# A change to a kernel

A Trainium2 kernel in raw Bass. Each change is traced through the code before it is run; then its result is given, and at the end why.

## The inputs

From the reference program:

~~~python
D_MODEL = 1024
BATCH = 1
SEQ = 256
DEPTH = 2
CTX_LEN = 256
GRID_W = 64
ROPE_BASE = 10000.0
NORM_EPS = 1e-6
LN_EPS = 1e-5
NEG_INF = -1e30
N_MOD = 9
FFN_RES = 0.5
D_FF = 2816
A_HEADS = 8
A_KV_HEADS = 2
A_HEAD_DIM = 64
A_WINDOW = 128
A_BLOCK = 128
B_CH = 512
B_KERNEL = 31
A_Q_W = A_HEADS * A_HEAD_DIM
A_KV_W = A_KV_HEADS * A_HEAD_DIM
AB_IN_W = A_Q_W + 2 * A_KV_W + 2 * B_CH
AB_OUT_W = A_Q_W + B_CH
C_HEADS = 8
C_Q_LORA = 256
C_KV_LORA = 256
C_NOPE = 128
C_ROPE = 64
C_V = 128
C_BLOCK = 128
kernel_name = "hybrid_prefix_dit_macaron_block"
_drawn_inputs = setup_inputs
def setup_inputs(seed: int = 0) -> dict:
    key = jax.random.key(seed)
    ks = jax.random.split(key, 32)
    f32 = jnp.float32
    n_even = (DEPTH + 1) // 2
    n_odd = DEPTH // 2
    def w(k, shape, fan_in, gain=1.0):
        return jax.random.normal(k, shape, f32) * (gain * fan_in ** -0.5)
    def ones_noise(k, shape):
        return 1.0 + 0.02 * jax.random.normal(k, shape, f32)
    def small(k, shape):
        return 0.02 * jax.random.normal(k, shape, f32)
    return {
        "x": jax.random.normal(ks[0], (BATCH, SEQ, D_MODEL), f32),
        "c": jax.random.normal(ks[1], (BATCH, D_MODEL), f32),
        "ctx": jax.random.normal(ks[2], (BATCH, CTX_LEN, D_MODEL), f32),
        "c_ctx": jax.random.normal(ks[3], (D_MODEL,), f32),
        "w_mod": w(ks[4], (DEPTH, D_MODEL, N_MOD * D_MODEL), D_MODEL, 0.5),
        "b_mod": small(ks[5], (DEPTH, N_MOD * D_MODEL)),
        "g_norm": ones_noise(ks[6], (DEPTH, 3, D_MODEL)),
        "ffn_w_in": w(ks[7], (DEPTH, 2, D_MODEL, 2 * D_FF), D_MODEL),
        "ffn_w_out": w(ks[8], (DEPTH, 2, D_FF, D_MODEL), D_FF),
        "ab_w_in": w(ks[9], (n_even, D_MODEL, AB_IN_W), D_MODEL),
        "a_sink": 0.5 * jax.random.normal(ks[10], (n_even, A_HEADS), f32),
        "b_w_dw": w(ks[11], (n_even, B_KERNEL, B_CH), B_KERNEL),
        "b_b_dw": small(ks[12], (n_even, B_CH)),
        "b_ln_g": ones_noise(ks[13], (n_even, B_CH)),
        "b_ln_b": small(ks[14], (n_even, B_CH)),
        "ab_w_out": w(ks[15], (n_even, AB_OUT_W, D_MODEL), AB_OUT_W),
        "c_w_dq": w(ks[16], (n_odd, D_MODEL, C_Q_LORA), D_MODEL),
        "c_g_q": ones_noise(ks[17], (n_odd, C_Q_LORA)),
        "c_w_uq": w(ks[18], (n_odd, C_Q_LORA, C_HEADS * (C_NOPE + C_ROPE)), C_Q_LORA),
        "c_w_dkv": w(ks[19], (n_odd, D_MODEL, C_KV_LORA + C_ROPE), D_MODEL),
        "c_g_kv": ones_noise(ks[20], (n_odd, C_KV_LORA)),
        "c_w_uk": w(ks[21], (n_odd, C_KV_LORA, C_HEADS * C_NOPE), C_KV_LORA),
        "c_w_uv": w(ks[22], (n_odd, C_KV_LORA, C_HEADS * C_V), C_KV_LORA),
        "c_w_o": w(ks[23], (n_odd, C_HEADS * C_V, D_MODEL), C_HEADS * C_V),
        "g_final": ones_noise(ks[24], (D_MODEL,)),
    }
def setup_inputs(seed=0):
    import zlib
    import numpy as np
    out = dict(_drawn_inputs(seed))
    spreads = {}
    factors = {'b_mod': 2.697,
     'g_norm': 8.0,
     'a_sink': 8.0,
     'b_b_dw': 28.725,
     'b_ln_g': 37.213,
     'b_ln_b': 41.964,
     'c_g_q': 8.0,
     'c_g_kv': 22.354,
     'g_final': 23.341}
    for name, (base, spread) in spreads.items():
        noise = np.random.default_rng([zlib.crc32(name.encode()), seed]).standard_normal(out[name].shape)
        drawn = base * np.exp(spread * noise) if base else spread * noise
        out[name] = __import__('jax').numpy.asarray(drawn.astype(out[name].dtype))
    for name, factor in factors.items():
        out[name] = (out[name] * factor).astype(out[name].dtype)
    return out
~~~

## The kernel

This version passes the check below. Parts that the changes do not touch are left out, as marked.

~~~python
from contextlib import ExitStack
import numpy as np
import concourse.bass as bass
from concourse import mybir
P = 128
D = 1024
DT = D // P
LAT, CTX = 256, 256
TOK = LAT + CTX
D_FF = 2816
GROUPS = (8, 8, 6)
SLAB = 2048
HALF = SLAB // 2
# ... lines 14 to 45 left out
FAST_BASE = {}
_n = 0
for _s, _groups in enumerate(FAST):
    for _g in _groups:
        FAST_BASE[_s, _g] = _n
        _n += GROUPS[_g]
QUARTER = SLAB // 4
# ... lines 53 to 58 stand in the diff
SPLIT = ("ab", "ffn1", "ffn2", "mla")
NORM_BASE, CALL = {}, {}
_n = _c = 0
for _name in NORMS:
# ... lines 63 to 85 left out
def build(nc, tokens, cond, gain, cond_cols, vecs, consts, wmod, wstream, out):
    F32, F32R, I32 = mybir.dt.float32, mybir.dt.float32r, mybir.dt.int32
    ALU, ACT, AX = mybir.AluOpType, mybir.ActivationFunctionType, mybir.AxisListType
    ds = bass.ds
    with ExitStack() as ctx:
        def sb(name, shape, dt=F32, where=ctx):
            return where.enter_context(nc.sbuf_tensor(name, shape, dt))
        def sem(name):
            return ctx.enter_context(nc.semaphore(name))
# ... lines 95 to 99 left out
        raw = sb("raw", [P, 2, SLAB])
        w_hi = sb("w_hi", [P, 2, SLAB], F32R)
        w_lo = sb("w_lo", [P, 2, SLAB], F32R)
# ... lines 103 to 145 left out
        with ExitStack() as fast:
            t_hi = sb("t_hi", [P, 4, 4, LAT], F32R, where=fast)
            t_lo = sb("t_lo", [P, 4, 4, LAT], F32R, where=fast)
            extra = sb("extra", [P, 2, 3 * QUARTER], where=fast)
# ... lines 150 to 173 left out
        gate_copy1, neg_u2, neg_u3, gate2 = sq[:, 0, 0:LAT], sq[:, 0, LAT:TOK], sq[:, 1, 0:LAT], sq[:, 1, LAT:TOK]
        up_sum = ss[:, 0]
        gate_row = gate_rows[:, 0:D]
        gain_row, result = mring[:, 0], mring[:, 1:3]
        raws = (raw[:, 0], raw[:, 1], spare[:])
# ... lines 179 to 183 left out
        sil, prod = work[:, 0:2], work[:, 2:4]
# ... lines 185 to 193 left out
        ps = [ctx.enter_context(nc.psum_tensor(f"ps{i}", [P, 512], F32)) for i in range(8)]
# ... lines 195 to 197 left out
        KV_BANK = 7
        AB_S_BANK, AB_O_BANK, LN_BANK = (0, 1), 2, 3
        GLU_BANKS = ((4, 5), (6, 7), (4, 5), (4, 5))
# ... lines 201 to 207 stand in the diff
        in_small = sem("in_small")
        raw_loaded = [sem(f"raw_loaded{i}") for i in range(3)]
        hi_ready = sem("hi_ready")
# ... lines 211 to 232 left out
        pair_free = sem("pair_free")
        sil_ready = sem("sil_ready")
# ... lines 235 to 244 left out
        out_free = [sem(f"out_free{i}") for i in range(2)]
# ... lines 246 to 286 left out
        stat_ready = sem("stat_ready")
        lat_copy = sem("lat_copy")
        y_ready = [sem(f"y_ready{i}") for i in range(2)]
# ... lines 290 to 296 stand in the diff
        part_hi = sem("part_hi")
        part_lo = sem("part_lo")
        prod_done = sem("prod_done")
        first_copied = sem("first_copied")
        combined = sem("combined")
# ... lines 302 to 318 left out
        FIRST_QUERY, SECOND_QUERY = slice(0, HALF), slice(HALF, SLAB)
# ... lines 320 to 347 left out
        def part_source(part, p):
            return (extra[:, p, 2 * QUARTER:3 * QUARTER], extra[:, p, 0:2 * QUARTER], raw[:, p, 0:2 * QUARTER],
                    raw[:, p, 2 * QUARTER:SLAB])[part]
        def value_at(i, factor, const):
            return const if i is None else i * factor + const
# ... lines 353 to 377 left out
        for i, parts in enumerate(MLA_STEPS):
            for t, (kind, n) in enumerate(parts):
# ... lines 380 to 383 left out
                elif kind == "q" and n >= 4:
                    even, odd = q_hi[:, n], q_lo[:, n]
# ... lines 386 to 432 left out
        def _(sp):
            def slab(w, slot, wait=None):
                if wait is not None:
                    sp.wait_ge(lo_ready, wait)
                sp.dma_start(raw[:, slot], wstream[ds(w, 1)].rearrange("a p n -> p (a n)")) \
                  .then_inc(raw_loaded[slot], 16)
            def mod_tile(n, slot, wait=None):
                if wait is not None:
                    sp.wait_ge(mod_dots, wait)
                sp.dma_start(mring[:, slot], wmod[ds(n, 1)].rearrange("a p n -> p (a n)")) \
                  .then_inc(mod_loaded[slot], 16)
            sp.dma_start(ccol[:], cond_cols).then_inc(in_cond, 16)
            for n in range(4):
                k = slice(2 * n, 2 * (n + 1))
                sp.dma_start(xT[:, k], tokens[:, k]).then_inc(in_tok[n], 16)
            sp.dma_start(cst[:], consts).then_inc(in_small, 16)
            sp.dma_start(vec[:], vecs).then_inc(in_small, 16)
# ... lines 450 to 453 left out
            sp.dma_start(cb[:], cond.partition_broadcast(P)).then_inc(in_rows, 16)
# ... lines 455 to 461 left out
            def both(w0, n0, turns):
                with sp.Fori(0, turns) as i:
# ... lines 464 to 476 left out
            n0 += 2 * MOD_STEPS
            for j in range(4):
                mod_tile(n0 + j, j, n0 + j - 3)
# ... lines 480 to 492 stand in the diff
                        quarter_loads(i + (w0 + j), (w0 + j) % 2, i + (w0 + j - 1))
            w1 = W_FFN2 + 6
            for g, size in enumerate(GROUPS):
                if g in FAST[2]:
                    if g == FAST[2][0]:
                        sp.wait_ge(mod_dots, 2 * MODT)
# ... lines 499 to 505 left out
            with sp.Fori(w1, W_FFN3 + 1, 2) as w:
                for j in range(2):
                    slab(w + j, (w1 + j) % 2, w + (j - 1))
            def last_slab(r, i=0):
                sp.dma_start(raws[last_place(r)], wstream[ds(i + (W_FFN3 + r), 1)].rearrange("a p n -> p (a n)")) \
                  .then_inc(raw_loaded[last_place(r)], 16)
            sp.wait_ge(lo_ready, W_FFN3 + 1)
            last_slab(2)
            sp.dma_start(gain_row, gain.partition_broadcast(P).rearrange("p a n -> p (a n)")).then_inc(in_gain, 16)
            with sp.Fori(0, (LAST_SLABS - 3) // 6) as i:
                for j in range(6):
                    sp.wait_ge(lo_ready, i * 6 + (W_FFN3 + j + 1))
                    last_slab(3 + j, i * 6)
            for n, (b, h) in enumerate(((0, 1), (0, 0), (1, 1), (1, 0))):
                sp.wait_ge(y_ready[h], b + 1)
                sp.dma_start(out[b * P:(b + 1) * P, h * D // 2:(h + 1) * D // 2],
                             result[:, b, h * D // 2:(h + 1) * D // 2]).then_inc(stored, 16)
            sp.wait_ge(stored, 16 * 4)
        @block.gpsimd
        def _(pool):
# ... lines 526 to 532 left out
            def split_lo(w, slot):
                pool.wait_ge(hi_ready, w + 1)
                pool.tensor_tensor(w_lo[:, slot], raw[:, slot], w_hi[:, slot].bitcast(F32),
                                   ALU.subtract).then_inc(lo_ready, 1)
# ... lines 537 to 549 left out
            def out_low(p):
                n = P * len(AB_UNITS[2 * p][1])
                pool.wait_ge(ot_hi, p + 1)
                pool.tensor_tensor(ab_out(h_lo, p), onorm[:, p % 2, 0:n], ab_out(h_hi, p).bitcast(F32),
                                   ALU.subtract).then_inc(ot_lo, 1)
# ... lines 555 to 559 left out
            for i in range(len(AB_UNITS) + 6):
                if i >= 7 and i % 2:
                    out_low((i - 7) // 2)
                if i == 5:
                    pool.wait_ge(y_hi_ready, 1)
                    pool.tensor_tensor(y_lo[:], ypad[:, 2], y_hi[:].bitcast(F32), ALU.subtract).then_inc(y_lo_ready, 1)
                if i == 8:
                    slot = Q23 % 2
                    pool.wait_ge(hi_ready, Q23 + 1)
                    pool.tensor_tensor(w_lo[:, slot, FIRST_QUERY], raw[:, slot, FIRST_QUERY],
                                       w_hi[:, slot, FIRST_QUERY].bitcast(F32), ALU.subtract).then_inc(query_lo, 1)
                if i == 11:
                    slot = Q23 % 2
                    pool.wait_ge(query_hi, 1)
                    pool.tensor_tensor(w_lo[:, slot, SECOND_QUERY], raw[:, slot, SECOND_QUERY],
                                       w_hi[:, slot, SECOND_QUERY].bitcast(F32), ALU.subtract).then_inc(lo_ready, 1)
# ... lines 576 to 578 left out
                    add_taps(at, at + ADDS_AT[i])
                    at += ADDS_AT[i]
                if i == LN_UNIT:
                    pool.wait_ge(ln_sum, 1)
# ... lines 583 to 595 stand in the diff
            for s, groups in enumerate(FAST):
                for g in groups:
                    w = FFN_W[s] + sum(size + 4 for size in GROUPS[:g])
                    for j in range(GROUPS[g]):
                        weight_sums(FAST_BASE[s, g] + j, w + j)
# ... lines 601 to 609 left out
        def _(act):
            def split_hi(w, slot, base, i=None):
                value = 16 * (base // 2 + 1)
                act.wait_ge(raw_loaded[slot], value if i is None else i * 16 + value)
                act.activation(w_hi[:, slot], raw[:, slot], ACT.Copy).then_inc(hi_ready, 1)
# ... lines 615 to 630 left out
            def both_tail(name, w, b):
                for j in range(2):
                    act.wait_ge(slab_done, w + j + 1)
                    split_hi(w + j + 2, (w + j) % 2, w + j + 2)
                    for t in range(2):
                        act.wait_ge(out_free[t], b + j + 3)
# ... lines 637 to 643 left out
                for t in range(2):
                    act.wait_ge(out_free[t], b + 5)
# ... lines 646 to 649 left out
                for t in range(2):
                    act.wait_ge(out_free[t], b + 6)
                    square(name, 4, xT[:, 6 + t, half(1)], ss[:, 1, half(t)])
                modulated(name, 1)
            def lat_tail(name, w, b):
                for j in range(4):
# ... lines 656 to 658 left out
                    for t in range(2):
                        act.wait_ge(out_free[t], b + j + 3)
                        square(name, 2 * j, xT[:, 2 * j + t, half(0)], sq[:, t, half(0)])
                if w + 5 < N_SLABS:
                    act.wait_ge(slab_done, w + 4)
                    split_hi(w + 5, (w + 1) % 2, w + 5)
# ... lines 665 to 675 stand in the diff
                   .then_inc(hi_ready if part == 3 else part_hi, 1)
            def fast_step(w, f, n, q, i=None, ahead=True):
                p = n % 2
                act.wait_ge(prod_done, value_at(i, N_PROD, N_PROD * n + 1))
                act.activation(gate_copy1, ps[GATE1_BANK[p]][:, 0:LAT], ACT.Copy).then_inc(first_copied, 1)
                if ahead:
                    part_high(0, n + 1, w + 1, 1 - p, i)
                    act.wait_ge(prod_done, value_at(i, N_PROD, N_PROD * n + 3))
                    part_high(1, n + 1, w + 1, 1 - p, i)
                    act.wait_ge(prod_done, value_at(i, N_PROD, N_PROD * n + 5))
                    part_high(2, n + 1, w + 1, 1 - p, i)
                else:
                    act.wait_ge(prod_done, N_PROD * n + 4)
# ... lines 689 to 701 stand in the diff
            def fast_group(w, f, n, size):
                with act.Fori(0, size - 3, 2) as i:
                    for j in range(2):
# ... lines 705 to 707 left out
            def plain_outs(s, g, w, b):
                if g + 1 not in FAST[s]:
                    with act.Fori(0, 3, 2) as i:
                        for j in range(2):
                            act.wait_ge(slab_done, i + (w + j + 1))
                            act.wait_ge(raw_loaded[(w + j) % 2], i * 8 + 16 * ((w + j + 2) // 2 + 1))
                            act.activation(w_hi[:, (w + j) % 2], raw[:, (w + j) % 2],
# ... lines 715 to 724 left out
                n = FAST_BASE[s, g + 1]
# ... lines 726 to 734 left out
            def ffn(s, nt, tail):
                w, f, b = FFN_W[s], s * FFN_STEPS, B_FFN[s]
                for g, size in enumerate(GROUPS):
                    if g in FAST[s]:
                        fast_group(w, f, FAST_BASE[s, g], size)
# ... lines 740 to 745 left out
                    with act.Fori(0, size - 1, 2) as i:
                        for j in range(2):
                            act.wait_ge(slab_done, i + (w + j + 1))
                            act.activation(sil[:, (f + j) % 2, 0:nt], ps[2 * ((f + j) % 2)][:, 0:nt],
                                           ACT.Silu).then_inc(sil_ready, 1)
                            act.wait_ge(pair_free, i + (f + j + 3))
                            act.activation(h_hi[:, ds(i + j, 1), 0:nt].rearrange("p a n -> p (a n)"),
                                           prod[:, (f + j) % 2, 0:nt], ACT.Copy).then_inc(hhi_ready, 1)
                            act.wait_ge(raw_loaded[(w + j) % 2], i * 8 + 16 * ((w + j + 2) // 2 + 1))
                            act.activation(w_hi[:, (w + j) % 2], raw[:, (w + j) % 2],
# ... lines 756 to 805 left out
            act.activation(cpad[:, :, 0:2], ccol[:], ACT.Silu).then_inc(cond_ready, 1)
# ... lines 807 to 822 left out
            act.activation(cb[:], cb[:], ACT.Silu).then_inc(cond_ready, 1)
# ... lines 824 to 1018 left out
            def last_hidden(f, r, i=None):
# ... lines 1020 to 1022 left out
                act.wait_ge(pair_free, k0(f0 + f + 3))
# ... lines 1024 to 1051 left out
        def _(dve):
# ... lines 1053 to 1064 left out
            def mod_store(n, done):
                dve.wait_ge(mod_dots, done)
                dve.tensor_copy(modc[:, :, ds(n, 4)], stage[:]).then_inc(mod_cols, 4)
# ... lines 1068 to 1085 left out
            def add_square(name, n, sq_part, sum_part):
                dve.wait_ge(sq_ready, SUM_BASE[name] + n + 1)
                dve.wait_ge(ss_sum, SUM_BASE[name] + n)
                dve.tensor_tensor(sum_part, sum_part, sq_part, ALU.add).then_inc(ss_sum, 1)
# ... lines 1090 to 1122 left out
            def norm_apply(name, bank, tiles, nt, src, dst_hi, dst_lo):
                base = NORM_BASE[name]
                dve.wait_ge(rstd_bc, CALL[name] + 1)
                for k in range(tiles + 1):
# ... lines 1127 to 1129 left out
                    if k >= 1:
                        e = k - 1
                        dve.wait_ge(nhi_ready, base + e + 1)
                        dve.tensor_tensor(dst_lo(e), full[:, e % 2, 0:nt], dst_hi(e).bitcast(F32),
                                          ALU.subtract).then_inc(normed, 1)
# ... lines 1135 to 1142 left out
            def low_tiles(name, v):
                s, base = SUB[name], NORM_BASE[name] + v * DT
                for k in range(DT):
                    dve.wait_ge(nhi_ready, base + k + 1)
                    dve.scalar_tensor_tensor(out=a_lo[:, k, half(v)], in0=scaled[:, k], scalar=shift[:, s, v, k:k + 1],
                                             in1=a_hi[:, k, half(v)].bitcast(F32),
                                             op0=ALU.add, op1=ALU.subtract).then_inc(normed, 1)
# ... lines 1150 to 1153 left out
            def both_tail(s, name, w, b):
                def bank(j, t):
                    return ps[OUTB + 2 * (j % 2) + t]
                for j in range(2):
                    for t in range(2):
                        dve.wait_ge(*((slab_done, w + j + 1) if t else (tile0_done, b + j + 1)))
                        residual(s, 2 * j + t, 0, bank(j, t))
                        residual(s, 2 * j + t, 1, bank(j, t)).then_inc(out_free[t], 1)
# ... lines 1162 to 1174 left out
                residual(s, 4, 1, bank(2, 0)).then_inc(out_free[0], 1)
                rsqrt(CALL[name], ps[HALF_BANK[0]][:, 0:2], 0, 1.0 / D, NORM_EPS)
                dve.wait_ge(slab_done, w + 3)
                residual(s, 5, 1, bank(2, 1)).then_inc(out_free[1], 1)
                scale_tiles(name, 0, CALL[name], ps[HALF_BANK[0]][:, 0:LAT])
                low_tiles(name, 0)
                for t in range(2):
                    dve.wait_ge(*((slab_done, w + 4) if t else (tile0_done, b + 4)))
                    residual(s, 6 + t, 1, bank(3, t)).then_inc(out_free[t], 1)
# ... lines 1184 to 1207 left out
            def out_tiles(s, b, w, j, nt, i=None):
                k = (lambda x: x) if i is None else (lambda x: i + x)
                for t in range(2):
# ... lines 1211 to 1213 left out
                    for v in range(nt // LAT):
# ... lines 1215 to 1217 left out
                        else:
                            x, g = xT[:, ds(m, 1), c].rearrange("p a n -> p (a n)"), gate[:, s, v, ds(m, 1)]
                        last = dve.scalar_tensor_tensor(out=x, in0=bank[:, c], scalar=g, in1=x,
                                                        op0=ALU.mult, op1=ALU.add)
                    last.then_inc(out_free[t], 1)
            def split_lo(w, slot, i=None):
                dve.wait_ge(hi_ready, w + 1 if i is None else i + (w + 1))
                dve.tensor_tensor(w_lo[:, slot], raw[:, slot], w_hi[:, slot].bitcast(F32),
                                  ALU.subtract).then_inc(lo_ready, 1)
            def part_low(part, n, w, p, i=None):
                if part == 3:
                    dve.wait_ge(hi_ready, value_at(i, 1, w + 1))
                else:
                    dve.wait_ge(part_hi, value_at(i, 3, 3 * n + part + 1))
                dve.tensor_tensor(ring_lo[:, RING[part]], part_source(part, p), ring_hi[:, RING[part]].bitcast(F32),
                                  ALU.subtract).then_inc(lo_ready if part == 3 else part_lo, 1)
            def hidden_low(f, p, q, i=None):
                dve.wait_ge(hhi_ready, value_at(i, 1, f + 1))
                if i is None:
                    hi, lo = h_hi[:, q], h_lo[:, q]
                else:
                    hi, lo = (x[:, ds(i + q, 1)].rearrange("p a n -> p (a n)") for x in (h_hi, h_lo))
                dve.tensor_tensor(lo, prod[:, p], hi.bitcast(F32), ALU.subtract).then_inc(hid_ready, 1)
            def fast_step(w, f, n, q, i=None, ahead=True, behind=True):
                p = n % 2
                def product(k):
# ... lines 1244 to 1251 stand in the diff
                if behind:
                    hidden_low(f - 1, 1 - p, q - 1, i)
                product(3)
# ... lines 1255 to 1280 stand in the diff
                with dve.Fori(0, size - 5, 2) as i:
                    for j in range(2, 4):
                        fast_step(w + j, f + j, n + j, j, i)
# ... lines 1284 to 1287 left out
            def token_sums(j):
                p0, p1, p2, p3 = (part_view(x) for x in t_parts)
                if j == 0:
# ... lines 1291 to 1294 left out
                    dve.tensor_tensor(p0, p0, p1, ALU.subtract).then_inc(t_sum, 1)
                else:
                    dve.tensor_tensor(p1, p3, p1, ALU.subtract).then_inc(t_sum, 1)
# ... lines 1298 to 1301 left out
                    dve.tensor_tensor(p2, p3, p2, ALU.subtract).then_inc(t_sum, 1)
            def token_lows():
                for c in range(4):
                    dve.wait_ge(t_high, c + 1)
                    k = T_ORDER[c]
                    dve.tensor_tensor(t_lo[:, k].rearrange("p k n -> p (k n)"), t_parts[T_PLACE[c]],
                                      t_hi[:, k].rearrange("p k n -> p (k n)").bitcast(F32),
                                      ALU.subtract).then_inc(t_low, 1)
            def ffn(s, nt, tail, n0=0, finals=()):
# ... lines 1311 to 1317 left out
                for g, size in enumerate(GROUPS):
                    if g in FAST[s]:
                        fast_group(w, f, FAST_BASE[s, g], size)
# ... lines 1321 to 1323 left out
                    for q0, q1, dots in turns:
                        with dve.Fori(0, q1 - q0 - 1, 2) as i:
                            for j in range(2):
                                slot = (f + j) % 2
                                dve.wait_ge(sil_ready, i + (f + q0 + j + 1))
                                dve.tensor_tensor(prod[:, slot, 0:nt], sil[:, slot, 0:nt], ps[2 * slot + 1][:, 0:nt],
                                                  ALU.mult).then_inc(pair_free, 1)
# ... lines 1331 to 1335 left out
                                dve.tensor_tensor(lo, prod[:, slot, 0:nt], hi, ALU.subtract).then_inc(hid_ready, 1)
# ... lines 1337 to 1451 left out
            def attention(units, u0, pt_hi_buf, pt_lo_buf, out_to):
                for i in range(len(units) + 6):
# ... lines 1454 to 1484 left out
                    if 3 <= i < len(units) + 3:
# ... lines 1486 to 1488 left out
                        dve.tensor_tensor(pt_unit(pt_lo_buf, e, qts), pt_bank(e, qts),
                                          pt_unit(pt_hi_buf, e, qts).bitcast(F32), ALU.subtract).then_inc(pt_lo, 1)
                    if i >= 7 and i % 2:
                        p = (i - 7) // 2
                        dve.wait_ge(ot_hi, u0 // 2 + p + 1)
                        dve.tensor_tensor(out_to(a_lo, p), pair_out[:], out_to(a_hi, p).bitcast(F32),
                                          ALU.subtract).then_inc(ot_lo, 1)
            dve.memset(rt[:], 0.0).then_inc(out_free[0], 2)
            dve.memset(mtmp[:], 0.0).then_inc(out_free[1], 2)
            dve.memset(rinv[:], 0.0).then_inc(pair_free, 2)
# ... lines 1499 to 1679 left out
            def last_low(r, i=None):
                dve.wait_ge(hi_ready, W_FFN3 + r + 1 if i is None else i * 6 + (W_FFN3 + r + 1))
                at = last_place(r)
                dve.tensor_tensor(low_slabs[at], raws[at], high_slabs[at].bitcast(F32), ALU.subtract).then_inc(lo_ready, 1)
            def last_gated(r, i=None):
                at, n = last_place(r), last_loaded(r)
                dve.wait_ge(raw_loaded[at], n if i is None else i * 32 + n)
# ... lines 1687 to 1691 left out
            def last_hidden(f, r, i=None):
                k0 = (lambda x: x) if i is None else (lambda x: x + i * 4)
                slot = f % 2
                dve.wait_ge(sil_ready, k0(f0 + f + 1))
                dve.tensor_tensor(prod[:, slot, HIGH_PART], sil[:, slot, HIGH_PART], ps[2 * slot + 1][:, HIGH_PART],
                                  ALU.mult).then_inc(pair_free, 1)
                dve.wait_ge(hhi_ready, k0(f0 + f + 1))
                dve.tensor_tensor(h_lo[:, f % 4, HIGH_PART], prod[:, slot, HIGH_PART],
                                  h_hi[:, f % 4, HIGH_PART].bitcast(F32), ALU.subtract).then_inc(hid_ready, 1)
# ... lines 1701 to 1734 left out
        def _(pe):
# ... lines 1736 to 1747 left out
            def sweep(name, w, banks, v, part, tiles=range(DT)):
# ... lines 1749 to 1751 left out
                for k in tiles:
# ... lines 1753 to 1756 left out
                    for t in range(2):
                        c0 = t * HALF + k * P
# ... lines 1759 to 1805 left out
            def out_slab(b, slot, j, kt, operand, nt, w, i=None, waits=None, first=0):
                k0 = (lambda x: x) if i is None else (lambda x: i + x)
                pe.wait_ge(lo_ready, k0(w + j + 1))
                for t in range(2):
                    pe.wait_ge(out_free[t], k0(b + j + 1))
                def product(t, k):
                    return passes(ps[OUTB + 2 * ((b + j) % 2) + t][:, 0:nt], *weights(slot, (t * kt + k) * P),
                                  *operand(k, slice(0, nt)), k == 0, k == kt - 1)
# ... lines 1814 to 1828 left out
            def both_tail(name, b, w, kt, operand, inputs):
                if name == "ffn1":
# ... lines 1831 to 1840 left out
                    for t in range(2):
                        pe.wait_ge(out_free[t], b + 2)
# ... lines 1843 to 1850 left out
                def product(v, j, t):
                    c = half(v)
                    if v:
                        pe.wait_ge(lat_added, 4 * SPLIT.index(name) + 2 * (j - 2) + t + 1)
                    for k in range(kt):
                        last = passes(ps[OUTB + 2 * (j % 2) + t][:, c], *weights((w + j) % 2, (t * kt + k) * P),
                                      *operand(k, c), k == 0, k == kt - 1)
                    return last
                for j in range(2, 4):
                    pe.wait_ge(lo_ready, w + j + 1)
                    for t in range(2):
                        pe.wait_ge(out_free[t], b + j + 1)
                        product(0, j, t).then_inc(lat_done, 1)
                product(1, 2, 0).then_inc(tile0_done, 1)
                half_colsum(name, 0)
                product(1, 2, 1).then_inc(slab_done, 1)
                token_spread(CALL[name], HALF_BANK[0], 0, 2)
                product(1, 3, 0).then_inc(tile0_done, 1)
                product(1, 3, 1).then_inc(slab_done, 1)
            def plain_slab(w, f, nt, i):
                p, slot = f % 2, w % 2
                pe.wait_ge(hi_ready, i + (w + 1))
                pe.wait_ge(pair_free, i + (f + 1))
# ... lines 1874 to 1880 left out
                for t in range(2):
                    bank = ps[2 * p + t][:, 0:nt]
                    for k in range(DT):
                        _, lo = weights(slot, t * HALF + k * P)
# ... lines 1885 to 1899 stand in the diff
                        if r in (0, 1, 3, 5):
                            if ready == 3:
                                pe.wait_ge(hi_ready if high else lo_ready, i + (w + 1))
# ... lines 1903 to 1909 stand in the diff
                                                 stop=end and not high and k == 3, skip_group_check=True)
                    last.then_inc(slab_done if r == 6 else prod_done, 1)
                pe.wait_ge(pair_free, i + (f + 1))
# ... lines 1913 to 1925 stand in the diff
                for g, size in enumerate(GROUPS):
                    if g == 0 and s:
# ... lines 1928 to 1939 stand in the diff
                                plain_slab(w + j, f + j, nt, i)
                    w, f = w + size, f + size
                    def hidden(k, f=f, size=size):
# ... lines 1943 to 2031 left out
            def first_products(w, k, parts, done=False):
                for part in parts:
# ... lines 2034 to 2042 left out
                    for t in range(2):
                        c0 = t * HALF + k * P
# ... lines 2045 to 2083 left out
            def slab_products(c, first, last):
                slab = GLU_SLAB[c]
                order = [(t, part, k) for t in (1, 0) for part in range(3) for k in range(DT)]
                for t, part, k in order[first:last]:
# ... lines 2088 to 2094 left out
                    c0 = t * HALF + k * P
# ... lines 2096 to 2100 left out
            def query_products(t, first, last):
                order = [(part, k) for part in (0, 1, 2) for k in range(DT)]
                for part, k in order[first:last]:
# ... lines 2104 to 2112 left out
                    c0 = t * HALF + k * P
# ... lines 2114 to 2117 left out
            def conv_products(first, last):
                order = [(part, tap) for part in (0, 1, 2) for tap in range(PE_TAPS)]
                for part, tap in order[first:last]:
# ... lines 2121 to 2125 left out
                    c0 = tap * P
# ... lines 2127 to 2308 left out
            def nope_keys(i, parts):
                for t in range(2):
                    m = 2 * (i - 4) + t
                    for part in parts:
                        for k in range(2):
                            lhs, rhs = (w_lo if part == 2 else w_hi), (l_lo if part == 1 else l_hi)
                            c0 = (2 * m + k) * P
# ... lines 2316 to 2361 left out
            def early_out(k):
                if k == 0:
                    pe.wait_ge(lo_ready, W_MLA + 7)
                    for t in range(2):
                        pe.wait_ge(out_free[t], B_MLA + 1)
# ... lines 2367 to 2379 left out
            def last_in(f, r, i=None):
# ... lines 2381 to 2383 left out
                pe.wait_ge(pair_free, f0 + f + 1 if i is None else i * 4 + (f0 + f + 1))
# ... lines 2385 to 2416 left out
            for t in range(2):
                pe.wait_ge(out_free[t], B_MLA + 5)
# ... lines 2419 to 2431 left out
            pe.wait_ge(pair_free, f0 + 2)
# ... lines 2433 to 2447 left out
def _tiles(w, rows, width):
    k, m = w.shape
    return w.reshape(rows, P, m // width, width).transpose(2, 1, 0, 3)
def _ffn_slabs(w_in, w_out, fast=()):
    n = D_FF // P
    gate_up = _tiles(w_in, DT, P).reshape(2, n, P, HALF)
    w_out = _tiles(w_out, n, P)
    slabs, at = [], 0
# ... lines 2456 to 2462 stand in the diff
            part = np.concatenate([part, np.zeros((4, P, SLAB - part.shape[2]), part.dtype)], axis=2)
        slabs.append(part)
        at += size
    return slabs
def _last_slabs(w_in, w_out):
    n = D_FF // P
    ins = _tiles(w_in, DT, P).reshape(2, n, P, HALF).transpose(1, 2, 0, 3).reshape(n, P, SLAB)
    outs = w_out.reshape(n // 2, 2, P, D).transpose(0, 2, 1, 3).reshape(n // 2, P, SLAB)
# ... lines 2471 to 2474 left out
def _pairs(w, rows):
    t = _tiles(w, rows, P)
    return t.reshape(t.shape[0] // 2, 2, P, rows * P).transpose(0, 2, 1, 3).reshape(-1, P, 2 * rows * P)
def _stream(ffn_w_in, ffn_w_out, ab_w_in, w_dw, ab_w_out, c_w_dq, c_w_uq, c_w_dkv, c_w_uk, c_w_uv, c_w_o):
    aq, akv = HEADS * A_DIM, A_KV * A_DIM
    wq = ab_w_in[:, :aq].reshape(D, 2, 4, A_DIM).transpose(0, 2, 1, 3).reshape(D, aq)
    ab_w_out = np.concatenate([ab_w_out[:aq].reshape(2, 4, A_DIM, D).transpose(1, 0, 2, 3).reshape(aq, D),
                               ab_w_out[aq:]], axis=0)
    wa, wg = ab_w_in[:, aq + 2 * akv:aq + 2 * akv + B_CH], ab_w_in[:, aq + 2 * akv + B_CH:]
    wconv = np.concatenate([wa.reshape(D, CT, 1, P), wg.reshape(D, CT, 1, P)], axis=2).reshape(D, 2 * B_CH)
    half, glu = aq // 2, 2 * P
    wab = np.concatenate([ab_w_in[:, aq:aq + 2 * akv], wq[:, :half], wconv], axis=1)
    taps = np.zeros((P, SLAB // P, P), np.float32)
    taps[np.arange(P), :, np.arange(P)] = w_dw[:SLAB // P, 2 * P:3 * P].T
    ab = [_pairs(wab, DT), taps.reshape(1, P, SLAB), _pairs(wq[:, half:], DT), _pairs(ab_w_out, DT)]
    uq = c_w_uq.reshape(LORA, HEADS, NOPE + ROPE)
    uq = np.concatenate([uq[:, :, :NOPE].reshape(LORA, -1), uq[:, :, NOPE:].reshape(LORA, -1)], axis=1)
    uq = _tiles(uq, 2, P).transpose(1, 0, 2, 3).reshape(P, 3 * HALF)
    kr = np.concatenate([c_w_dkv[:, LORA:], c_w_dkv[:, LORA:]], axis=1)
    kr = _tiles(kr, DT, P).reshape(P, HALF)
    mla = [_pairs(c_w_dq, DT), _pairs(c_w_dkv[:, :LORA], DT),
           np.concatenate([kr, uq[:, :HALF]], axis=1)[None], uq[:, HALF:][None],
           _tiles(c_w_uk, 2, P).transpose(1, 0, 2, 3).reshape(1, P, SLAB),
           c_w_uv.reshape(2, P, D).transpose(1, 0, 2).reshape(1, P, SLAB),
# ... lines 2499 to 2504 left out
def _columns(a):
    return a.reshape(-1, P).T
# ... lines 2507 to 2556 left out
~~~

## The check

Each version is built for the chip and then run in the instruction-level simulator with its race detector on. The run must end, and the outputs must be finite and agree with the reference within bounds. A version can fail by a data race, a semaphore race, a deadlock, NaN or inf, wrong values, a read of memory that it has not written, or a refusal by the build. The simulator fills memory that was never written with NaN and refuses most reads of bytes that still belong to an earlier tile. The race detector takes semaphore waits and drains, with what follows from them, as order. Queue order serves between TensorE's matmuls and transposes, except in the row-tile case below; on another engine it does not order a compute instruction's write after an earlier compute instruction's read, whatever the distance. It also counts as data races, when nothing orders them, two engines on one PSUM bank and 32-partition quadrant, reads included; two matmuls from different row tiles of one tiling mode into one bank and quadrant; and two Pool instructions in which different Q7 cores both read or both write the same 16 partitions, the cores being counted from each operand's start partition. A wait on an engine's compute instruction covers its earlier compute instructions. Most reads of SBUF or PSUM bytes last written under another tensor's name are refused, padding included.

## Change 1, to the kernel above

~~~diff
--- before.py
+++ after.py
@@ -53,6 +53,7 @@
 RING = (slice(0, QUARTER), slice(QUARTER, 3 * QUARTER), slice(3 * QUARTER, 5 * QUARTER),
         slice(5 * QUARTER, 7 * QUARTER))
 N_COMB, N_PROD = 5, 6
+PLACE = (0, 1, 2, 4, 3, 5, 6)
 T_ORDER, T_PLACE = (0, 2, 1, 3), (0, 1, 3, 2)
 NORMS = ("ffn0", "ab", "ln", "ffn1", "ffn2", "mla", "ckv", "ffn3", "final")
 NORM_TILES = {"ffn0": 2 * DT, "ab": 2 * DT, "ln": 4, "ffn1": 2 * DT, "ffn2": 2 * DT, "mla": 2 * DT, "ckv": 2}
@@ -201,7 +202,7 @@
         HALF_BANK = (2, 4)
         MOD_BANK = (4, 5)
         mod_rows_sb = ss[:, 1]
-        GATE1_BANK, GATE2_BANK, ODD_BANK, MID_BANK = (0, 1), 2, 3, 4
+        GATE1_BANK, GATE2_BANK, ODD_BANK, MID_BANK, UP_BANK = (0, 1), (2, 7), 3, 4, (5, 6)
         in_tok = [sem(f"in_tok{i}") for i in range(4)]
         in_cond = sem("in_cond")
         in_rows = sem("in_rows")
@@ -290,7 +291,7 @@
         kr_zeros = sem("kr_zeros")
         key_zeros = sem("key_zeros")
         fast_loaded = [sem(f"fast_loaded{i}") for i in range(2)]
-        row_added = sem("row_added")
+        row_added = [sem(f"row_added{i}") for i in range(2)]
         col_added = sem("col_added")
         three_added = sem("three_added")
         four_added = sem("four_added")
@@ -480,13 +481,12 @@
             both(W_FFN2 + 4, n0 + 4, 1)
             assert n0 + 2 * LAST_MODS == 2 * MODT
             def quarter_loads(w, p, wait):
+                def blocks(c0, c1):
+                    return wstream[ds(w, 1), :, c0 * QUARTER:c1 * QUARTER].rearrange("a p n -> p (a n)")
                 sp.wait_ge(lo_ready, wait)
-                sp.dma_start(extra[:, p, 2 * QUARTER:3 * QUARTER],
-                             wstream[ds(w, 1), :, 3 * QUARTER:SLAB].rearrange("a p n -> p (a n)")) \
-                  .then_inc(fast_loaded[p], 16)
-                sp.dma_start(raw[:, p, 0:3 * QUARTER],
-                             wstream[ds(w, 1), :, 0:3 * QUARTER].rearrange("a p n -> p (a n)")) \
-                  .then_inc(raw_loaded[p], 16)
+                sp.dma_start(extra[:, p, QUARTER:3 * QUARTER], blocks(1, 3)).then_inc(fast_loaded[p], 16)
+                sp.dma_start(raw[:, p, 0:2 * QUARTER], blocks(0, 2)).then_inc(raw_loaded[p], 16)
+                sp.dma_start(raw[:, p, 2 * QUARTER:3 * QUARTER], blocks(3, 4)).then_inc(fast_loaded[p], 16)
             def fast_loads(w0, size):
                 with sp.Fori(0, size - 1, 2) as i:
                     for j in range(2):
@@ -583,13 +583,13 @@
                     split_lo(W_AB + 9, (W_AB + 9) % 2)
             def weight_sums(n, w):
                 p = n % 2
-                pool.wait_ge(fast_loaded[p], 16 * (n // 2 + 1))
+                pool.wait_ge(fast_loaded[p], 32 * (n // 2 + 1))
                 pool.wait_ge(raw_loaded[p], 16 * (w // 2 + 1))
-                a22, a21, a12, s4 = (raw[:, p, c * QUARTER:(c + 1) * QUARTER] for c in range(4))
+                a22, s1, a12, s4 = (raw[:, p, c * QUARTER:(c + 1) * QUARTER] for c in range(4))
                 s2, s3, a11 = (extra[:, p, c * QUARTER:(c + 1) * QUARTER] for c in range(3))
-                pool.tensor_tensor(s3, a11, a21, ALU.add).then_inc(col_added, 1)
-                pool.tensor_tensor(a21, a21, a22, ALU.add).then_inc(row_added, 1)
-                pool.wait_ge(col_added, n + 1)
+                pool.dma_start(s3, a11, accum_op=ALU.add).then_inc(col_added, 16)
+                pool.dma_start(s1, a22, accum_op=ALU.add).then_inc(row_added[p], 16)
+                pool.wait_ge(col_added, 16 * (n + 1))
                 pool.tensor_tensor(s2, s3, a22, ALU.add).then_inc(three_added, 1)
                 pool.wait_ge(three_added, n + 1)
                 pool.tensor_tensor(s4, s2, a12, ALU.add).then_inc(four_added, 1)
@@ -665,11 +665,11 @@
                     modulated(name, 0)
             def part_high(part, n, w, p, i=None):
                 if part == 0:
-                    act.wait_ge(fast_loaded[p], value_at(i, 8, 16 * (n // 2 + 1)))
+                    act.wait_ge(fast_loaded[p], value_at(i, 16, 32 * (n // 2 + 1)))
                 if part == 1:
                     act.wait_ge(three_added, value_at(i, 1, n + 1))
                 if part == 2:
-                    act.wait_ge(row_added, value_at(i, 1, n + 1))
+                    act.wait_ge(row_added[p], value_at(i, 8, 16 * (n // 2 + 1)))
                 if part == 3:
                     act.wait_ge(four_added, value_at(i, 1, n + 1))
                 act.activation(ring_hi[:, RING[part]], part_source(part, p), ACT.Copy) \
@@ -689,13 +689,13 @@
                     split_hi(w + 1, (w + 1) % 2, w + 1)
                 act.wait_ge(prod_done, value_at(i, N_PROD, N_PROD * n + 6))
                 act.activation(sil[:, p, 0:LAT], ps[GATE1_BANK[p]][:, 0:LAT], ACT.Silu)
+                act.wait_ge(combined, value_at(i, N_COMB, N_COMB * n + 5))
+                act.activation(sil[:, p, LAT:TOK], gate2, ACT.Silu).then_inc(sil_ready, 1)
                 act.wait_ge(slab_done, value_at(i, 1, w + 1))
                 if ahead:
                     part_high(3, n + 1, w + 1, 1 - p, i)
                 else:
                     split_hi(w + 2, w % 2, w + 2)
-                act.wait_ge(combined, value_at(i, N_COMB, N_COMB * n + 5))
-                act.activation(sil[:, p, LAT:TOK], gate2, ACT.Silu).then_inc(sil_ready, 1)
                 act.wait_ge(pair_free, value_at(i, 1, f + 3))
                 dst = h_hi[:, q] if i is None else h_hi[:, ds(i + q, 1)].rearrange("p a n -> p (a n)")
                 act.activation(dst, prod[:, p], ACT.Copy).then_inc(hhi_ready, 1)
@@ -1244,8 +1244,6 @@
                     dve.wait_ge(prod_done, value_at(i, N_PROD, N_PROD * n + k))
                 def earlier(k):
                     dve.wait_ge(combined, value_at(i, N_COMB, N_COMB * n + k))
-                if ahead:
-                    part_low(0, n + 1, w + 1, 1 - p, i)
                 product(2)
                 dve.wait_ge(first_copied, value_at(i, 1, n + 1))
                 dve.tensor_tensor(neg_u2, ps[ODD_BANK][:, 0:LAT], gate_copy1, ALU.subtract).then_inc(combined, 1)
@@ -1255,26 +1253,27 @@
                 earlier(1)
                 dve.tensor_tensor(neg_u3, neg_u2, ps[MID_BANK][:, 0:LAT], ALU.subtract).then_inc(combined, 1)
                 if ahead:
+                    part_low(0, n + 1, w + 1, 1 - p, i)
                     part_low(1, n + 1, w + 1, 1 - p, i)
                 product(4)
                 earlier(2)
-                dve.tensor_tensor(up_sum[:, 0:LAT], neg_u3, ps[ODD_BANK][:, 0:LAT], ALU.subtract).then_inc(combined, 1)
+                dve.tensor_tensor(up_sum[:, LAT:TOK], neg_u3, ps[GATE2_BANK[p]][:, 0:LAT],
+                                  ALU.subtract).then_inc(combined, 1)
                 product(5)
-                dve.tensor_tensor(up_sum[:, LAT:TOK], neg_u3, ps[GATE2_BANK][:, 0:LAT],
-                                  ALU.subtract).then_inc(combined, 1)
+                dve.tensor_tensor(up_sum[:, 0:LAT], neg_u3, ps[UP_BANK[p]][:, 0:LAT], ALU.subtract).then_inc(combined, 1)
                 if ahead:
                     part_low(2, n + 1, w + 1, 1 - p, i)
                 else:
                     split_lo(w + 1, (w + 1) % 2)
                 dve.wait_ge(slab_done, value_at(i, 1, w + 1))
-                dve.tensor_tensor(gate2, ps[GATE2_BANK][:, 0:LAT], neg_u2, ALU.subtract).then_inc(combined, 1)
-                if ahead:
-                    part_low(3, n + 1, w + 1, 1 - p, i)
+                dve.tensor_tensor(gate2, ps[GATE2_BANK[p]][:, 0:LAT], neg_u2, ALU.subtract).then_inc(combined, 1)
                 dve.wait_ge(sil_ready, value_at(i, 1, f + 1))
                 earlier(4)
                 dve.tensor_tensor(prod[:, p].rearrange("p (v b n) -> p b v n", v=2, b=2),
                                   sil[:, p].rearrange("p (b v n) -> p b v n", v=2, b=2),
                                   up_sum.rearrange("p (b v n) -> p b v n", v=2, b=2), ALU.mult).then_inc(pair_free, 1)
+                if ahead:
+                    part_low(3, n + 1, w + 1, 1 - p, i)
             def fast_group(w, f, n, size):
                 fast_step(w, f, n, 0, None, True, False)
                 fast_step(w + 1, f + 1, n + 1, 1)
@@ -1885,15 +1884,14 @@
                         last = pe.matmul(bank, lo, a_hi[:, k, 0:nt], start=False, stop=k == DT - 1,
                                          skip_group_check=True)
                 last.then_inc(slab_done, 1)
-            def fast_slab(w, f, n, i):
+            def fast_slab(w, f, n, b, i):
                 p = n % 2
-                gate1, gate2_bank, odd, mid = (ps[c][:, 0:LAT] for c in (GATE1_BANK[p], GATE2_BANK, ODD_BANK, MID_BANK))
+                gate1, gate2_bank, odd, mid, up = (ps[c][:, 0:LAT] for c in (GATE1_BANK[p], GATE2_BANK[p], ODD_BANK,
+                                                                             MID_BANK, UP_BANK[p]))
                 def plain_part(kk, b):
                     return lambda x, k: token_part(x[0][:, 4 * kk + k], b)
                 def sum_part(c):
                     return lambda x, k: x[1][:, c, k]
-                def comb(k):
-                    pe.wait_ge(combined, i * N_COMB + (N_COMB * n + k))
                 def product(r, bank, moving, start, end):
                     ready = (0, 1, 1, 2, 2, 3, 3)[r]
                     for high in (True, False):
@@ -1903,7 +1901,7 @@
                             else:
                                 pe.wait_ge(part_hi if high else part_lo, i * 3 + (3 * n + ready + 1))
                         for k in range(4):
-                            c0 = r * QUARTER + k * P
+                            c0 = PLACE[r] * QUARTER + k * P
                             for x in ((a_hi, t_hi), (a_lo, t_lo)) if high else ((a_hi, t_hi),):
                                 last = pe.matmul(bank, (ring_hi if high else ring_lo)[:, c0:c0 + P], moving(x, k),
                                                  start=start and high and k == 0 and x[0] is a_hi,
@@ -1913,13 +1911,14 @@
                 product(0, gate1, plain_part(0, 0), True, False)
                 product(1, odd, sum_part(1), True, True)
                 product(2, mid, sum_part(2), True, True)
-                comb(1)
-                product(3, odd, sum_part(3), True, True)
-                pe.wait_ge(pair_free, i + (f + 2))
-                product(4, gate2_bank, sum_part(0), True, False)
+                if p:
+                    for t in range(2):
+                        pe.wait_ge(out_free[t], b + 2)
+                product(3, gate2_bank, sum_part(0), True, False)
+                product(4, up, sum_part(3), True, True)
                 pe.wait_ge(first_copied, i + (n + 1))
                 product(5, gate1, plain_part(1, 0), False, True)
-                comb(4)
+                pe.wait_ge(combined, i * N_COMB + (N_COMB * n + 3))
                 product(6, gate2_bank, plain_part(1, 1), False, True)
             def ffn(s, name, nt, tail):
                 w, f, b = FFN_W[s], s * FFN_STEPS, B_FFN[s]
@@ -1928,12 +1927,13 @@
                         pe.wait_ge(pair_free, f + 2)
                         head(name, w)
                     if g in FAST[s]:
-                        pe.wait_ge(out_free[0], b + 1)
+                        for t in range(2):
+                            pe.wait_ge(out_free[t], b + 1)
                         if g == FAST[s][0]:
                             pe.wait_ge(t_low, 4)
                         with pe.Fori(0, size - 1, 2) as i:
                             for j in range(2):
-                                fast_slab(w + j, f + j, FAST_BASE[s, g] + j, i)
+                                fast_slab(w + j, f + j, FAST_BASE[s, g] + j, b, i)
                     else:
                         with pe.Fori(0 if g else 2, size - 1, 2) as i:
                             for j in range(2):
@@ -2456,7 +2456,7 @@
     for g, size in enumerate(GROUPS):
         part = gate_up[:, at:at + size].transpose(1, 2, 0, 3).reshape(size, P, SLAB)
         if g in fast:
-            part = part.reshape(size, P, 4, QUARTER)[:, :, (3, 2, 1, 0)].reshape(size, P, SLAB)
+            part = part.reshape(size, P, 4, QUARTER)[:, :, (3, 2, 0, 1)].reshape(size, P, SLAB)
         slabs.append(part)
         part = w_out[:, :, at:at + size].reshape(4, 2, P, size * P).transpose(0, 2, 1, 3).reshape(4, P, 2 * size * P)
         if part.shape[2] < SLAB:
~~~

### Trace

1. The hunks in order.
 - `PLACE` maps product number to ring block.
 - Banks: `GATE2_BANK` becomes (2, 7), and `UP_BANK` (5, 6) is new.
 - `row_added` becomes two semaphores.
 - `quarter_loads`: three DMAs, 32 on `fast_loaded[p]` and 16 on `raw_loaded[p]`.
 - `weight_sums`: two Pool additions become accumulating DMAs with increments of 16.
 - `part_high`: wait values for parts 0 and 2.
 - ACT `fast_step`: second Silu moved before the `slab_done` wait.
 - DVE `fast_step`: `part_low(0)` and `part_low(3)` moved, and the two `up_sum` halves swapped.
 - PE `fast_slab`: products 3 and 4 swapped, `comb(1)` and `pair_free f+2` removed, `comb(4)` now 3, `out_free` waits added.
 - Host order (3,2,1,0) becomes (3,2,0,1).

2. Do the host blocks reach the right places? A slab's quarters are gate k0-3 (a11), gate k4-7 (a12), up k0-3 (a21), up k4-7 (a22). Under (3,2,0,1) the stream holds a22, a21, a11, a12. `extra[QUARTER:3*QUARTER]` takes blocks 1,2, so s3 starts as a21 and a11 sits in block 2. `raw[0:2Q]` takes a22 and a21, the latter under the name s1. `raw[2Q:3Q]` takes block 3, a12. Then s3 = a21+a11, s1 = a21+a22, s2 = s3+a22, s4 = s2+a12, the old sums.

3. Ring contents through `part_source` are a11 | s2, s3 | a22, s1 | a12, s4, which is blocks 0 to 6. Product 3 reads `PLACE[3]`=4, s1, with `sum_part(0)`. Product 4 reads block 3, a22, with `sum_part(3)`. Each pairing equals the old one. Both blocks belong to part 2, and the wait at r=3 precedes both.

4. Counts. With n=0 Pool waits `fast_loaded[0]` at 32, n=2 at 64, n=7 at 128 on slot 1. `part_high` gives i*16 + 32*(n//2+1), and i steps by 2, so 32 more per turn. `row_added[p]` gives i*8 + 16*(n//2+1), 16 per turn. Two DMAs share `fast_loaded[p]`; can 32 be reached early? Only by a third DMA on it, and that belongs to slab w+2, issued after `lo_ready` reaches w+1. That increment follows `four_added`, which follows Pool's wait. Only the full total of both is ever waited for.

5. The accumulating DMAs. The Trainium skill's page "DMA: Bandwidth & Descriptors" ties accumulate to SWDGE, issued from GpSimd, and these are `pool.dma_start`. It also warns that any other access to the accumulated bytes must wait for the semaphore.
 - The s3 destination is loaded under `fast_loaded` and s1 under `raw_loaded`; both waits stand before the issue.
 - Pool reads s3 only after `col_added` reaches 16*(n+1).
 - ACT reads s1 only after `row_added[p]`.
 - The source a22 is meanwhile only read.
 Could `row_added[p]` mix n and n+2? The load of n+2 waits for the `lo_ready` of n, behind `part_high(3)`, which ACT issues after its row wait for n. `fp32` to `fp32` involves no cast.

6. Reloading the buffers: `quarter_loads` waits `lo_ready` at w-1, hence the `part_low(3)` of slab w-2. That comes after `part_low(0..2)` on DVE, and its `hi_ready` wait covers ACT's reads. Pool's reads and the row DMA are covered through `four_added` and `row_added`. The new piece `raw[2Q:3Q]` is under the same wait.

7. PSUM at a middle slab n, f. Products 1 and 2 overwrite banks 3 and 4. Their readers of n-1 are `combined` 1 and 2, and PE waited for 5(n-1)+3 before product 6. `ODD_BANK` no longer takes a second product, so `comb(1)` has nothing left to guard. Gate2 and up alternate by p, so the previous writer of a bank is n-2. `pair_free` ≥ f+1, from an initial 2, says f-2's multiply is done, and that follows its `combined` 4 and 5. Product 6 accumulates into gate2 after `combined` 3, now exactly the DVE read of gate2. That DVE read waits `product(4)`, which counts r=0..3, and r=3 is gate2. `product(5)` then covers up. The increments were swapped together with the reads.

8. Banks 5, 6, 7 against output slabs. `out_slab` uses OUTB+2*((b+j)%2)+t; the value of OUTB is on an unprinted line, though the old `out_free[0]` wait for bank 4 agrees with OUTB=4 and even b. `out_free` starts at 2, so b+1 for both t means that slabs up to b-2 are evacuated: banks 4 and 5, used by p=0. Odd slabs wait b+2: slab b-1, banks 6 and 7. Group sizes 8, 8, 6 keep the first n even. DVE evacuates all four output slabs before it enters `fast_group`, so the wait b+2 cannot depend on the slab being computed.

9. Leaving the group: output slab b writes 4 and 5. Bank 5's last reader is slab size-2, covered by the last slab's `combined` 3. Banks 6 and 7, read by the last slab's `combined` 4 and 5, are written by j=1. The k sweep of j=0 needs the last hidden tile, made after that multiply. The hidden waits are in left-out lines. Entering: bank 2 without `pair_free f+2` is touched later than bank 3, and the preceding output slabs needed every hidden tile.

10. Can the moved ACT Silu deadlock? It waits for `combined` 5, for which DVE needs `part_low(2)` and `slab_done`. `part_high(2)` is earlier on ACT, and in the not-ahead case so is `split_hi(w+1)`. PE needs `combined` 3 and `first_copied`, both earlier. `part_high(3)` now comes later, but `part_low(3)` follows DVE's multiply. PE of n needs none of n+1's parts. No cycle appears.

11. Same-engine hazards on DVE. `up_sum` of n+1 overwrites what the multiply of n read: `hidden_low(f)` first waits `hhi_ready`, which ACT raises after the `pair_free` of f. `neg_u2` and `neg_u3` are covered by `sil_ready`, which follows `combined` 5. The multiply reads both halves after `earlier(4)`, now the second of them; the first is older on the same engine. `gate_copy1` is rewritten only after ACT waited for `combined` 5. `part_low(0)` waits `part_hi`, so ring block 0's PE reads are finished.

12. No fault is found. The riskiest access is the s1 accumulation left in flight while Pool goes on, closed by `act.wait_ge(row_added[p], ...)`. Next is odd slabs writing banks 6 and 7, closed by `pe.wait_ge(out_free[t], b + 2)`. What remains open is confined to unprinted lines such as OUTB and FAST. The forecast is a pass.

Verdict before the run: it passes the check (chance of passing: 80 in 100).

### Result

The version failed with a data race.

~~~text
RaceCondition: Single-core race (core 0)
WRITE(w_hi) without proper synchronization with prior op READ(w_hi) which is PE instruction #5923, but this WRITE is only synchronized with PE instructions through #5921.
Prior Instruction I-10662 :  PE Matmult out=[dt.float32@ps6_set:[[512, 128], [1, 256]]] in=[dt.float32r@t_lo_set+3072:[[4096, 128], [1, 256]], dt.float32r@w_hi_set+1536:[[4096, 128], [1, 128]]] start_tensor_calc=False stop_tensor_calc=False tile_size=(128, 128) tile_position=(0, 0) 
Current Instruction I-2102 : ACT Activation wait:S[raw_loaded0]>=816 out=[dt.float32r@w_hi_set:[[4096, 128], [1, 2048]]] in=[dt.float32@raw_set:[[4096, 128], [1, 2048]], 0, 1, 0] func=ActivationFunctionType.Copy  update:S[hi_ready]++1
~~~

## Trying a fix

The prior line is PE's product 4 on an odd slab: `ps6` is `UP_BANK[1]`, `t_lo` offset 3072 = 3*4*256 is `sum_part(3)`, and `w_hi` column 1536 is block 3. The current line is ACT's whole-slab `split_hi(w + 1, ...)` into slot 0, columns 0 to 2047, blocks 0 to 3; 816 = 16*51 fits slab 100. In the not-ahead branch it follows only `prod_done` at `N_PROD * n + 4`, which counts products 0 to 3. `PLACE` set this off: product 3 now reads block 4 and product 4 block 3, so four products no longer free slot 0. The repair must wait for the fifth. Raising this count keeps the new product order. DVE's `split_lo(w + 1, ...)` already follows `product(5)`, and the ahead branch's part 2 waits for 5.

~~~diff
--- before.py
+++ after.py
@@ -686,5 +686,5 @@
                     part_high(2, n + 1, w + 1, 1 - p, i)
                 else:
-                    act.wait_ge(prod_done, N_PROD * n + 4)
+                    act.wait_ge(prod_done, N_PROD * n + 5)
                     split_hi(w + 1, (w + 1) % 2, w + 1)
                 act.wait_ge(prod_done, value_at(i, N_PROD, N_PROD * n + 6))
~~~

Count 5 covers products 0 to 4, hence every read of blocks 0 to 3, before ACT overwrites slot 0. No cycle arises: product 4 needs part 2, split in the previous step, and the `out_free` counts, nothing that ACT does after this wait; `first_copied` is raised before it. The later `split_hi(w + 2, ...)` follows `slab_done`. The remaining risk is a second fault in left-out uses of banks 5, 6 and 7, hidden by this one; a pass is likelier. Chance of passing: 82 in 100.

The patched version passed the check.

The run confirms that count 5 closes the race, and nothing further hidden failed this check; the patched version was not run on a chip. The patch cures the fault: the new order is exactly the missing one. It gives up the overlap of that split with product 4 and keeps the rest of the change. Moving `split_hi(w + 1, ...)` below the next wait, for 6, would also serve, with more order than needed.

## Why change 1 failed

The rule is that a wait on a count frees only the blocks that the counted products read. Before the change, products 0 to 3 read ring blocks 0 to 3 in that order, so the old count matched the slot exactly. The result on a chip could be wrong: the Trainium skill's page "Trainium Architecture — The Big Picture" says that engines synchronise only through semaphores, so ACT may put output weights where the up product still reads.

The trace in hindsight. Step 3 is true but stops short. It closed on "the wait at r=3 precedes both", which checks when the blocks are filled and leaves their release unexamined. Step 10 met `split_hi(w+1)` but tested it only for deadlock.

Reading `act.wait_ge(prod_done, N_PROD * n + 4)` against `PLACE` would have shown the fault: four products now cover blocks 0, 1, 2 and 4, while the split overwrites blocks 0 to 3.

Of the other ring releases the trace checked only block 0, in step 11; all of those printed hold. `part_high(0)`, `part_high(1)` and `part_high(2)` follow counts 1, 3 and 5, which cover blocks 0, 1 to 2 and 3 to 4, and `part_high(3)` follows `slab_done`.

The false step is 12. "No fault is found" is wrong, and so is "What remains open is confined to unprinted lines", since `PLACE` and the wait that it invalidates are both printed.

To carry over. When a change permutes which buffer block each counted step reads, recount every wait that releases those blocks for overwriting, the last iteration's separate branch included, as well as the waits that fill them.
